# A change to a kernel

A Trainium2 kernel in Tile for eight cores. Each change is traced through the code before it is run; then its result is given, and at the end why.

## The inputs

From the reference program:

~~~python
D_MODEL = 1024
BATCH = 1
SEQ = 2048
DEPTH = 1
GRID_W = 64
N_HEADS = 8
N_KV_HEADS = 2
HEAD_DIM = 64
GQA_GROUP = N_HEADS // N_KV_HEADS
ATTN_WIDTH = N_HEADS * HEAD_DIM
KV_WIDTH = N_KV_HEADS * HEAD_DIM
LRU_WIDTH = D_MODEL - ATTN_WIDTH
LRU_BLOCKS = 8
LRU_BLOCK = LRU_WIDTH // LRU_BLOCKS
LRU_C = 8.0
LRU_CONV_W = 4
D_FF = 3 * D_MODEL
FFN_CONV_W = 3
Q_BLOCK = 128
ROPE_THETA = 10000.0
EPS = 1e-6
IN_WIDTH = ATTN_WIDTH + 2 * KV_WIDTH + 2 * LRU_WIDTH
kernel_name = "hymba_attn_rglru_convffn_encoder"
_drawn_inputs = setup_float32
def setup_float32(seed: int = 0) -> dict:
    key = jax.random.key(0)
    ks = jax.random.split(key, 32)
    f32 = jnp.float32
    def nrm(k, shape, scale):
        return jax.random.normal(k, shape, f32) * scale
    def gain(k, shape):
        return 1.0 + 0.02 * jax.random.normal(k, shape, f32)
    def lam_init(k):
        u = jax.random.uniform(k, (DEPTH, LRU_WIDTH), f32, 0.9, 0.999)
        a = u ** (1.0 / LRU_C)
        return jnp.log(a) - jnp.log1p(-a)
    L = DEPTH
    return {
        "x": jax.random.normal(ks[0], (BATCH, SEQ, D_MODEL), f32),
        "norm1_g": gain(ks[1], (L, D_MODEL)),
        "w_in": nrm(ks[2], (L, D_MODEL, IN_WIDTH), D_MODEL ** -0.5),
        "q_norm_g": gain(ks[3], (L, HEAD_DIM)),
        "k_norm_g": gain(ks[4], (L, HEAD_DIM)),
        "lru_conv_w": nrm(ks[5], (L, LRU_CONV_W, LRU_WIDTH), LRU_CONV_W ** -0.5),
        "lru_conv_b": nrm(ks[6], (L, LRU_WIDTH), 0.01),
        "wa_f": nrm(ks[7], (L, LRU_BLOCKS, LRU_BLOCK, LRU_BLOCK), LRU_BLOCK ** -0.5),
        "ba_f": nrm(ks[8], (L, LRU_BLOCKS, LRU_BLOCK), 0.01),
        "wx_f": nrm(ks[9], (L, LRU_BLOCKS, LRU_BLOCK, LRU_BLOCK), LRU_BLOCK ** -0.5),
        "bx_f": nrm(ks[10], (L, LRU_BLOCKS, LRU_BLOCK), 0.01),
        "lam_f": lam_init(ks[11]),
        "wa_b": nrm(ks[12], (L, LRU_BLOCKS, LRU_BLOCK, LRU_BLOCK), LRU_BLOCK ** -0.5),
        "ba_b": nrm(ks[13], (L, LRU_BLOCKS, LRU_BLOCK), 0.01),
        "wx_b": nrm(ks[14], (L, LRU_BLOCKS, LRU_BLOCK, LRU_BLOCK), LRU_BLOCK ** -0.5),
        "bx_b": nrm(ks[15], (L, LRU_BLOCKS, LRU_BLOCK), 0.01),
        "lam_b": lam_init(ks[16]),
        "w_out": nrm(ks[17], (L, D_MODEL, D_MODEL), D_MODEL ** -0.5),
        "norm2_g": gain(ks[18], (L, D_MODEL)),
        "w_up": nrm(ks[19], (L, D_MODEL, 2 * D_FF), D_MODEL ** -0.5),
        "up_conv_w": nrm(ks[20], (L, FFN_CONV_W, 2 * D_FF), FFN_CONV_W ** -0.5),
        "up_conv_b": nrm(ks[21], (L, 2 * D_FF), 0.01),
        "w_down": nrm(ks[22], (L, D_FF, D_MODEL), D_FF ** -0.5),
        "final_g": gain(ks[23], (D_MODEL,)),
    }
def setup_float32(seed=0):
    import zlib
    import numpy as np
    out = dict(_drawn_inputs(seed))
    spreads = {}
    factors = {'norm1_g': 4.126,
     'q_norm_g': 8.0,
     'k_norm_g': 8.0,
     'ba_f': 43.027,
     'bx_f': 40.27,
     'ba_b': 47.772,
     'bx_b': 43.629,
     'norm2_g': 11.763,
     'up_conv_b': 22.38,
     'final_g': 8.447}
    for name, (base, spread) in spreads.items():
        noise = np.random.default_rng([zlib.crc32(name.encode()), seed]).standard_normal(out[name].shape)
        drawn = base * np.exp(spread * noise) if base else spread * noise
        out[name] = __import__('jax').numpy.asarray(drawn.astype(out[name].dtype))
    for name, factor in factors.items():
        out[name] = (out[name] * factor).astype(out[name].dtype)
    return out
def setup_inputs():
    return {k: jnp.asarray(v).astype(jnp.bfloat16) for k, v in setup_float32(0).items()}
~~~

## The kernel

This version passes the check below. Parts that the changes do not touch are left out, as marked.

~~~python
import numpy as np
import concourse.bass as bass
import concourse.tile as tile
from concourse import mybir
from concourse.libnrt import PhysicalAddress, logical_to_physical_core_id
from concourse.masks import make_identity
from concourse.replica_groups import get_dma_mask_from_physical
F32, BF = mybir.dt.float32, mybir.dt.bfloat16
ACT = mybir.ActivationFunctionType
ALU = mybir.AluOpType
AX = mybir.AxisListType
EPS = 1e-6
GROUPS = [list(range(8))]
# ... lines 14 to 23 left out
def _rope_tables():
# ... lines 25 to 27 left out
    for half, pos in enumerate((t // 64, t % 64)):
        ang = pos.astype(np.float32)[:, None] * inv[None, :].astype(np.float32)
        o = half * 32
        cos[:, o:o + 16] = cos[:, o + 16:o + 32] = np.cos(ang)
        sin[:, o:o + 16], sin[:, o + 16:o + 32] = -np.sin(ang), np.sin(ang)
    return np.concatenate([cos, sin], axis=1)
# ... lines 34 to 38 left out
class _Peer:
    def __init__(self, arm, rank):
        base = arm.logical - arm.logical % 8
        phys = logical_to_physical_core_id(base + rank, arm.node_id_4)
# ... lines 43 to 59 stand in the diff
        p = _Peer(arm, 0)
        cc.remote_dma_fused([bass.RemoteDMATransfer(
            dma_engine_mask=p.mask, srcs=[src],
            dsts=[bass.Dst(dst_of(me), rid=p.rid, pnc=p.pnc, write_sem=sem.sem)])])
        if me == 0:
            base = arm.logical
            n = 0
            for r in range(8):
                phys = logical_to_physical_core_id(base + r, arm.node_id_4)
                n += bin(get_dma_mask_from_physical(phys, int(arm) % 128)).count("1")
            cc.wait_inc(sem, n, acquire=acquire)
def kernel(tc, ins, outs):
    nc = tc.nc
    out = outs[0]
    pid = nc.sync.partition_id()
    gpid = nc.gpsimd.partition_id()
    rope_c = nc.inline_tensor(_rope_tables(), name="rope_tab")
    mask_c = nc.inline_tensor(_halo_mask(), name="halo_mask")
    x2d, w_in2, w_out2 = ins["x"][0], ins["w_in"][0], ins["w_out"][0]
    w_up2, w_down2 = ins["w_up"][0], ins["w_down"][0]
    from contextlib import ExitStack
    with ExitStack() as st:
# ... lines 82 to 93 stand in the diff
        fgb = wts.tile([128, 1024], BF, name="fgb")
        mixT = wts.tile([128, 2050], BF, name="mixT")
        rcv2 = [wts.tile([128, 8, 130], BF, name=f"rcv2_{h}") for h in range(2)]
        w_up_sb, w_dn = [], []
        def chunk(j):
            pool = st.enter_context(tc.tile_pool(name=f"chunk{j}", bufs=1, reuse_waits="tile"))
            w_up_sb.append(pool.tile([128, 2, 8, 768], BF, name=f"w_up{j}"))
            w_dn.append(pool.tile([128, 6, 1024], BF, name=f"w_dn{j}"))
        def load_chunk(j):
            for e in range(2):
                c0 = j * 768 + e * 3072
                nc.sync.dma_start(out=w_up_sb[j][:, e], in_=w_up2[:, c0:c0 + 768].rearrange("(k p) c -> p k c", p=128))
            nc.sync.dma_start(out=w_dn[j][:], in_=w_down2[j * 768:j * 768 + 768].rearrange("(i p) d -> p i d", p=128))
# ... lines 107 to 134 stand in the diff
        crow = const.tile([96, 2, 128], BF, name="crow")
        lpr = const.tile([128, 4], BF, name="lp")
        wd = const.tile([64, 4], BF, name="wd")
        mask = const.tile([128, 4], F32, name="mask")
        bda = const.tile([128, 128], BF, name="bda")
        bdx = const.tile([128, 128], BF, name="bdx")
        nc.vector.memset(bda[:], 0.0)
        nc.vector.memset(bdx[:], 0.0)
# ... lines 143 to 150 stand in the diff
            nc.gpsimd.dma_start(out=lpr[pr, 2:3], in_=ins["lam_" + t][0:1, :].rearrange("o p -> p o"))
            nc.gpsimd.dma_start(out=lpr[pr, 0:1], in_=ins["ba_" + t][0].rearrange("o p -> p o"))
            nc.gpsimd.dma_start(out=lpr[pr, 1:2], in_=ins["bx_" + t][0].rearrange("o p -> p o"))
            nc.gpsimd.dma_start(out=lpr[pr, 3:4], in_=ins["lru_conv_b"][0:1, :].rearrange("o p -> p o"))
# ... lines 155 to 161 stand in the diff
        nc.vector.memset(mhalf[:], -0.5)
# ... lines 163 to 171 stand in the diff
        nc.vector.tensor_copy(wdf[:], wd[:])
        la = const.tile([128, 4], F32, name="la")
        nc.scalar.activation(la[:, 0:1], lpf[:, 2:3], ACT.Abs)
        nc.scalar.activation(la[:, 1:2], la[:, 0:1], ACT.Exp, scale=-1.0)
        nc.scalar.activation(la[:, 2:3], la[:, 1:2], ACT.Ln, bias=1.0)
        nc.vector.scalar_tensor_tensor(la[:, 3:4], lpf[:, 2:3], 0.0, la[:, 2:3], op0=ALU.min, op1=ALU.subtract)
        cl = const.tile([128, 4], F32, name="cl")
        nc.vector.tensor_scalar(cl[:, 0:1], la[:, 3:4], 4.0, None, op0=ALU.mult)
        nc.vector.tensor_scalar(cl[:, 1:2], la[:, 3:4], 8.0, None, op0=ALU.mult)
        nc.vector.tensor_scalar(cl[:, 2:4], lpf[:, 0:2], 0.5, None, op0=ALU.mult)
        lnh = const.tile([128, 1], F32, name="lnh")
        nc.vector.memset(lnh[:], float(np.log(0.5)))
        dg = const.tile([64, 4, 128], BF, name="dg")
        for j in range(4):
            for h in range(2):
                nc.vector.tensor_scalar(dg[:, j, h * 64:h * 64 + 64], ident[0:64, 0:64], wdf[:, j:j + 1], None, op0=ALU.mult)
        sel = const.tile([128, 2, 128], BF, name="sel")
# ... lines 189 to 292 stand in the diff
        gate(crow[0:1, 0, 0:1])
        for j in range(4):
            src = ins["up_conv_w"][0, j] if j < 3 else ins["up_conv_b"][0]
            nc.sync.dma_start(out=crow[(j % 2) * 48:(j % 2) * 48 + 48, j // 2], in_=src.rearrange("(k p) -> k p", p=128))
        gate(w_out_sb[0:1, 0, 0:1])
        gate(w_out_sb[64:65, 0, 0:1])
        for h in range(2):
            nc.sync.dma_start(out=w_out_sb[h * 64:h * 64 + 64], in_=w_out2[h * 512:h * 512 + 512].rearrange("(r p) d -> p r d", p=64))
        for h in range(2):
            gate(xres[0:1, h, 0:1])
            nc.sync.dma_start(out=xres[:, h], in_=x2d[bass.ds(pid * 128 + h * 1024, 128), :])
# ... lines 304 to 312 left out
        for h in range(2):
            base = gpid * 128 + h * 1024
            for e, row in enumerate(((base + 2047) % 2048, (base + 128) % 2048)):
# ... lines 316 to 329 stand in the diff
        R = lpool.tile([128, 2048], F32, name="R")
# ... lines 331 to 454 stand in the diff
        def misc(shape, dt=F32):
            return pmp.tile(list(shape), dt, name="misc")
        pg2 = misc([128, 8], BF)
        nc.tensor.transpose(pg2[:], grow2[:], ident[0:8, 0:8])
        nc.vector.tensor_copy(gT[:, 8:16], pg2[:])
        cT = const.tile([128, 2, 96], F32, name="cT")
        for j in range(2):
            pc = misc([128, 96], BF)
            nc.tensor.transpose(pc[:], crow[:, j], ident[0:96, 0:96])
            nc.vector.tensor_copy(cT[:, j], pc[:])
        xhalo = const.tile([128, 2, 2, 8], BF, name="xhalo")
        pxh = misc([128, 32], BF)
        nc.tensor.transpose(pxh[:], xhrow[:], ident[0:32, 0:32])
        nc.vector.tensor_copy(xhalo[:].rearrange("p h e k -> p (h e k)"), pxh[:])
        ff = st.enter_context(tc.tile_pool(name="ff", bufs=1, side="right"))
        ff3 = st.enter_context(tc.tile_pool(name="ff3", bufs=4, side="right"))
# ... lines 471 to 473 left out
        def inv_rms(src, junk, tag):
            ss = ff.tile([128, 1], F32, name=tag)
            nc.scalar.activation(junk, src, ACT.Square, accum_out=ss[:])
            nc.gpsimd.tensor_scalar(ss[:], ss[:], 1.0 / 1024, EPS, op0=ALU.mult, op1=ALU.add)
            nc.gpsimd.tensor_tensor(ss[:], ss[:], mhalf[:, 0:1], op=ALU.pow)
            return ss
        def project(h):
            rc = rcv2[h]
            for n in range(2):
                px = misc([128, 512])
                for r in range(8):
                    nc.tensor.matmul(px[:], rc[:, r, 1:129], w_out_sb[:, r, n * 512:n * 512 + 512], start=(r == 0), stop=(r == 7))
                nc.vector.tensor_tensor(x1[h][:, n * 512:n * 512 + 512], px[:], xres[:, h, n * 512:n * 512 + 512], op=ALU.add)
            ss = inv_rms(x1[h][:], fin[h][:], f"ssx{h}")
            pha = misc([128, 8, 2])
            for d in range(8):
                for r in range(8):
                    nc.tensor.matmul(pha[:, d], w_out_sb[:, r, d * 128:d * 128 + 128], rc[:, r, 0:130:129], start=(r == 0), stop=(r == 7))
            xh = ff.tile([128, 2, 8], F32, name=f"xh{h}")
            nc.vector.tensor_tensor(xh[:], pha[:].rearrange("p d e -> p e d"), xhalo[:, h], op=ALU.add)
            sqh = ff.tile([128, 16], F32, name=f"sqh{h}")
            nc.vector.tensor_tensor(sqh[:], xh[:].rearrange("p e d -> p (e d)"), xh[:].rearrange("p e d -> p (e d)"), op=ALU.mult)
            psh = misc([128, 16])
            nc.tensor.matmul(psh[:], ones_f[:], sqh[:], start=True, stop=True)
            rh = ff.tile([128, 2], F32, name=f"rh{h}")
            nc.vector.tensor_reduce(rh[:], psh[:].rearrange("p (e d) -> p e d", e=2), axis=AX.X, op=ALU.add)
            nc.gpsimd.tensor_scalar(rh[:], rh[:], 1.0 / 1024, EPS, op0=ALU.mult, op1=ALU.add)
            nc.gpsimd.tensor_tensor(rh[:], rh[:], mhalf[:], op=ALU.pow)
            nc.vector.tensor_scalar(fin[h][:], x1[h][:], ss[:], None, op0=ALU.mult)
            pt = misc([128, 8, 128], BF)
            for k in range(8):
                nc.tensor.transpose(pt[:, k], fin[h][:, k * 128:k * 128 + 128], ident[:])
            nc.vector.tensor_tensor(h2T[h][:, :, 1:129], pt[:], gT[:, 8:16, None].to_broadcast([128, 8, 128]), op=ALU.mult)
            nc.vector.tensor_tensor(rh[:], rh[:], mask[:, h * 2:h * 2 + 2], op=ALU.mult)
            for e in range(2):
                nc.vector.scalar_tensor_tensor(h2T[h][:, :, e * 129], xh[:, e], rh[:, e:e + 1], gT[:, 8:16], op0=ALU.mult, op1=ALU.mult)
        def ffn(h, hooks):
            pd = pdp.tile([128, 1024], F32, name="pd")
            live = {}
            def up(i):
                pu = pup.tile([128, 2, 256], F32, name="pu")
                us = []
                for e in range(2):
                    for k in range(8):
                        nc.tensor.matmul(pu[:, e, 0:130], w_up_sb[i // 6][:, e, k, (i % 6) * 128:(i % 6) * 128 + 128], h2T[h][:, k], start=(k == 0), stop=(k == 7))
                    us.append(pu[:, e, 0:130])
                ys = []
                for e in range(2):
                    f = e * 24 + i
                    u = us[e]
                    y = ff3.tile([128, 128], F32, name=f"y{e}", bufs=3)
                    nc.scalar.activation(y[:], u[:, 1:129], ACT.Identity, scale=cT[:, 0, 48 + f:49 + f], bias=cT[:, 1, 48 + f:49 + f])
                    ys.append(y)
                for e in range(2):
                    f = e * 24 + i
                    u, y = us[e], ys[e]
                    nc.vector.scalar_tensor_tensor(y[:], u[:, 0:128], cT[:, 0, f:f + 1], y[:], op0=ALU.mult, op1=ALU.add)
                    yb = ff3.tile([128, 128], BF, name=f"yb{e}")
                    nc.vector.scalar_tensor_tensor(yb[:], u[:, 2:130], cT[:, 1, f:f + 1], y[:], op0=ALU.mult, op1=ALU.add)
                    live[i, e] = yb
            def act(i):
                gg = ff3.tile([128, 128], BF, name="gg")
                nc.scalar.activation(gg[:], live[i, 0][:], ACT.Gelu_apprx_tanh)
                gm = ff3.tile([128, 128], BF, name="gm")
                nc.vector.tensor_tensor(gm[:], gg[:], live[i, 1][:], op=ALU.mult)
# ... lines 539 to 554 left out
            nc.vector.tensor_tensor(x2[:], pd[:], x1[h][:], op=ALU.add)
            ss = inv_rms(x2[:], fin[h][:], f"ssf{h}")
            nc.vector.scalar_tensor_tensor(fin[h][:], x2[:], ss[:], fgb[:], op0=ALU.mult, op1=ALU.mult)
        def gather(h, gat):
# ... lines 559 to 568 stand in the diff
~~~

## The check

Each version is built for the chip and then run in the instruction-level simulator with its race detector on. The run must end, and the outputs must be finite and agree with the reference within bounds. A version can fail by a data race, a semaphore race, a deadlock, NaN or inf, wrong values, a read of memory that it has not written, or a refusal by the build. The simulator fills memory that was never written with NaN and refuses most reads of bytes that still belong to an earlier tile. Tile gives a tile its slot at its first write; tiles of one tag take their slots in the order in which the code first writes them, while other ready work may be reordered; a deadlock over slots is found when the kernel is built.

## Change 1, to the kernel above

~~~diff
--- before.py
+++ after.py
@@ -43,17 +43,32 @@
         pa = PhysicalAddress.from_phys(phys, node_id=arm.node_id_4)
         self.rank, self.rid, self.pnc = rank, pa.rid, pa.pnc
         self.mask = get_dma_mask_from_physical(int(arm) % 128, phys)
-def _engine_masks(peers, per):
-    free, got = 0xFFFF, {}
-    for p in sorted(peers, key=lambda p: bin(p.mask).count("1")):
-        m = 0
-        for e in range(16):
-            if (free & p.mask) >> e & 1 and bin(m).count("1") < per:
-                m |= 1 << e
-        assert bin(m).count("1") == per, (hex(p.mask), hex(free))
-        free &= ~m
-        got[p.rank] = m
-    return got
+def _engine_masks(peers):
+    for per in (4, 2, 1):
+        free, got = 0xFFFF, {}
+        for p in sorted(peers, key=lambda p: bin(p.mask).count("1")):
+            m = 0
+            for e in range(16):
+                if (free & p.mask) >> e & 1 and bin(m).count("1") < per:
+                    m |= 1 << e
+            free &= ~m
+            got[p.rank] = m
+        if all(bin(m).count("1") == per for m in got.values()):
+            return got, per
+    raise AssertionError("no engines")
+def _exchange(tc, cc, sem, group_of, src_of, dst_of, acquire):
+    for arm in tc.SwitchCoreId([mybir.EngineType.Pool], n=256):
+        me = arm.logical % 8
+        ranks = group_of(me)
+        peers = [_Peer(arm, r) for r in ranks]
+        masks, per = _engine_masks(peers)
+        cc.remote_dma_fused([
+            bass.RemoteDMATransfer(
+                dma_engine_mask=masks[p.rank],
+                pieces=[([src], [bass.Dst(dst, rid=p.rid, pnc=p.pnc, write_sem=sem.sem)])
+                        for src, dst in zip(src_of(k), dst_of(ranks.index(me)))])
+            for k, p in enumerate(peers)])
+        cc.wait_inc(sem, per * len(ranks), acquire=acquire)
 def _gather_to_0(tc, cc, sem, src, dst_of, acquire):
     for arm in tc.SwitchCoreId([mybir.EngineType.Pool], n=256):
         me = arm.logical % 8
@@ -82,12 +97,20 @@
         const = st.enter_context(tc.tile_pool(name="const", bufs=1))
         wts = st.enter_context(tc.tile_pool(name="wts", bufs=1))
         pst = ExitStack()
-        psum = pst.enter_context(tc.tile_pool(name="psum", bufs=3, space=bass.MemoryType.PSUM))
-        psmall = pst.enter_context(tc.tile_pool(name="psmall", bufs=2, space=bass.MemoryType.PSUM))
-        def big(dt=F32, shape=(128, 1024)):
-            return psum.tile(list(shape), dt, name="big")
-        def small(shape, dt=F32):
-            return psmall.tile(list(shape), dt, name="small")
+        P = bass.MemoryType.PSUM
+        mxp = pst.enter_context(tc.tile_pool(name="mxp", bufs=2, space=P))
+        exq = pst.enter_context(tc.tile_pool(name="exq", bufs=3, space=P))
+        smp = pst.enter_context(tc.tile_pool(name="smp", bufs=1, space=P))
+        smt = smp.tile([128, 4, 128], F32, name="smt")
+        sm_next = [0]
+        def mx():
+            return mxp.tile([128, 1024], F32, name="mx")
+        def ex(dt=F32):
+            return exq.tile([128, 512 if dt == F32 else 1024], dt, name="ex")
+        def sm(shape):
+            i = sm_next[0] % 4
+            sm_next[0] += 1
+            return smt[0:shape[0], i, 0:shape[1]]
         w_out_sb = wts.tile([128, 8, 1024], BF, name="w_out_sb")
         xres = wts.tile([128, 2, 1024], BF, name="xres")
         xhrow = wts.tile([32, 128], BF, name="xhrow")
@@ -107,28 +130,28 @@
         chunk(0)
         attx = ExitStack()
         att = attx.enter_context(tc.tile_pool(name="att", bufs=1, side="right"))
-        rcvq = att.tile([128, 8, 640], BF, name="rcvq")
-        rcvl = att.tile([128, 8, 256], BF, name="rcvl")
+        rcvq = att.tile([128, 4, 1280], BF, name="rcvq")
+        rcvl = att.tile([128, 4, 512], BF, name="rcvl")
         qaug = att.tile([65, 2048], BF, name="qaug")
         kaug = att.tile([65, 2048], BF, name="kaug")
         vaug = att.tile([128, 16, 65], BF, name="vaug")
         mcol = att.tile([128, 16], BF, name="mcol")
         ap2 = attx.enter_context(tc.tile_pool(name="ap2", bufs=2, side="right"))
-        ptp = attx.enter_context(tc.tile_pool(name="ptp", bufs=12, side="right"))
+        ptp = attx.enter_context(tc.tile_pool(name="ptp", bufs=24, side="right"))
         ph1 = ExitStack()
         p1 = ph1.enter_context(tc.tile_pool(name="p1", bufs=1, side="right"))
-        x_sb = p1.tile([128, 2, 1024], BF, name="x_sb")
-        wq_sb = p1.tile([128, 8, 768], BF, name="wq_sb")
-        wl_sb = p1.tile([128, 8, 1024], BF, name="wl_sb")
-        for a in range(2):
-            nc.sync.dma_start(out=x_sb[:, a], in_=x2d[bass.ds(pid * 256 + a * 128, 128), :])
-        def load_in(dst, c0, c1):
-            for hf in range(2):
-                nc.sync.dma_start(out=dst[:, hf * 4:hf * 4 + 4], in_=w_in2[hf * 512:hf * 512 + 512, c0:c1].rearrange("(k p) c -> p k c", p=128))
+        x_sb = p1.tile([128, 4, 1024], BF, name="x_sb")
+        wq_sb = p1.tile([128, 8, 384], BF, name="wq_sb")
+        wl_sb = p1.tile([128, 8, 512], BF, name="wl_sb")
+        r0 = pid % 4 * 512
+        for a in range(4):
+            nc.sync.dma_start(out=x_sb[:, a], in_=x2d[bass.ds(r0 + a * 128, 128), :])
+        def load_in(dst, c0, n, src):
+            nc.sync.dma_start(out=dst[:, :, c0:c0 + n], in_=w_in2[:, bass.ds(src, n)].rearrange("(k p) c -> p k c", p=128))
         nc.scalar.preload_act_table_set("natural_log_exp_and_others")
         ident = const.tile([128, 128], BF, name="ident")
         make_identity(nc, ident[:])
-        rope = p1.tile([128, 2, 128], F32, name="rope")
+        rope = p1.tile([128, 4, 128], F32, name="rope")
         g2 = p1.tile([128, 2, 64], BF, name="g2")
         grow = const.tile([8, 128], BF, name="grow")
         grow2 = const.tile([8, 128], BF, name="grow2")
@@ -143,8 +166,10 @@
         nc.scalar.dma_start(out=grow[:], in_=ins["norm1_g"][0].rearrange("(k p) -> k p", p=128))
         nc.scalar.dma_start(out=g2[:, 0], in_=ins["q_norm_g"][0:1, :].partition_broadcast(128))
         nc.scalar.dma_start(out=g2[:, 1], in_=ins["k_norm_g"][0:1, :].partition_broadcast(128))
-        nc.sync.dma_start(out=rope[:], in_=rope_c[bass.ds(pid * 256, 256), :].rearrange("(a p) d -> p a d", p=128))
-        load_in(wq_sb, 0, 768)
+        nc.sync.dma_start(out=rope[:], in_=rope_c[bass.ds(r0, 512), :].rearrange("(a p) d -> p a d", p=128))
+        load_in(wq_sb, 0, 256, pid // 4 * 256)
+        load_in(wq_sb, 256, 64, 512 + pid // 4 * 64)
+        load_in(wq_sb, 320, 64, 640 + pid // 4 * 64)
         nc.sync.dma_start(out=grow2[:], in_=ins["norm2_g"][0].rearrange("(k p) -> k p", p=128))
         for h, t in enumerate("fb"):
             pr = slice(h * 64, h * 64 + 64)
@@ -155,7 +180,8 @@
             nc.sync.dma_start(out=bda[pr, pr], in_=ins["wa_" + t][0, 0])
             nc.sync.dma_start(out=bdx[pr, pr], in_=ins["wx_" + t][0, 0])
         nc.sync.dma_start(out=wd[:], in_=ins["lru_conv_w"][0].rearrange("j p -> p j"))
-        load_in(wl_sb, 768, 1792)
+        load_in(wl_sb, 0, 256, 768 + pid // 4 * 256)
+        load_in(wl_sb, 256, 256, 1280 + pid // 4 * 256)
         eps_t = const.tile([128, 1], F32, name="eps_t")
         nc.vector.memset(eps_t[:], EPS)
         mhalf = const.tile([128, 2], F32, name="mhalf")
@@ -163,9 +189,9 @@
         ones_f = const.tile([128, 128], F32, name="ones_f")
         nc.vector.memset(ones_f[:], 1.0)
         gT = const.tile([128, 16], F32, name="gT")
-        pg = small([128, 8], BF)
-        nc.tensor.transpose(pg[:], grow[0:8], ident[0:8, 0:8])
-        nc.vector.tensor_copy(gT[:, 0:8], pg[:])
+        pg = sm([128, 8])
+        nc.tensor.matmul(pg, grow[:], ident[0:8, 0:8], start=True, stop=True)
+        nc.vector.tensor_copy(gT[:, 0:8], pg)
         lpf = const.tile([128, 4], F32, name="lpf")
         nc.vector.tensor_copy(lpf[:], lpr[:])
         wdf = const.tile([64, 4], F32, name="wdf")
@@ -189,104 +215,94 @@
         nc.vector.memset(sel[:], 0.0)
         nc.vector.tensor_copy(sel[0:64, 0, 64:128], ident[0:64, 0:64])
         nc.vector.tensor_copy(sel[64:128, 1, 64:128], ident[64:128, 64:128])
-        CS = p1.tile([128, 2, 2, 640], F32, name="CS")
-        CSs = p1.tile([128, 2, 2, 2, 64], F32, name="CSs")
+        CSs = p1.tile([128, 4, 2, 2, 64], F32, name="CSs")
+        CS = p1.tile([128, 4, 2, 320], F32, name="CS")
         for w in range(2):
             sc = (0.125, 1.0)[w]
-            nc.vector.scalar_tensor_tensor(CSs[:, :, 0, w], rope[:, :, 0:64], sc, g2[:, w, None].to_broadcast([128, 2, 64]).rearrange("p a d -> p a d"), op0=ALU.mult, op1=ALU.mult)
-            for a in range(2):
+            nc.vector.scalar_tensor_tensor(CSs[:, :, 0, w], rope[:, :, 0:64], sc, g2[:, w, None].to_broadcast([128, 4, 64]), op0=ALU.mult, op1=ALU.mult)
+            for a in range(4):
                 for e in range(2):
                     nc.vector.scalar_tensor_tensor(
                         CSs[:, a, 1, w].rearrange("p (u v i) -> p u v i", u=2, v=2)[:, :, e],
                         rope[:, a, 64:128].rearrange("p (u v i) -> p u v i", u=2, v=2)[:, :, e], sc,
                         g2[:, w].rearrange("p (u v i) -> p u v i", u=2, v=2)[:, :, 1 - e], op0=ALU.mult, op1=ALU.mult)
-        for a in range(2):
+        for a in range(4):
             for c in range(2):
-                for w, (h0, h1) in enumerate(((0, 8), (8, 10))):
-                    nc.gpsimd.tensor_copy(CS[:, a, c, h0 * 64:h1 * 64].rearrange("p (h d) -> p h d", d=64), CSs[:, a, c, w, None].to_broadcast([128, h1 - h0, 64]))
-        ss1 = p1.tile([128, 2], F32, name="ss1")
-        rs1 = p1.tile([128, 2], F32, name="rs1")
-        h_sb = p1.tile([128, 2, 1024], BF, name="h_sb")
-        hT = p1.tile([128, 8, 256], BF, name="hT")
-        for a in range(2):
-            nc.scalar.activation(h_sb[:, a], x_sb[:, a], ACT.Square, accum_out=ss1[:, a:a + 1])
+                nc.gpsimd.tensor_copy(CS[:, a, c, 0:256].rearrange("p (h d) -> p h d", d=64), CSs[:, a, c, 0, None].to_broadcast([128, 4, 64]))
+                nc.gpsimd.tensor_copy(CS[:, a, c, 256:320], CSs[:, a, c, 1])
+        ss1 = p1.tile([128, 4], F32, name="ss1")
+        rs1 = p1.tile([128, 4], F32, name="rs1")
+        h_sb = p1.tile([128, 4, 1024], BF, name="h_sb")
+        hT = p1.tile([128, 8, 512], BF, name="hT")
+        for a in range(4):
+            if a % 2:
+                nc.vector.scalar_tensor_tensor(h_sb[:, a], x_sb[:, a], 1.0, x_sb[:, a], op0=ALU.mult, op1=ALU.mult, accum_out=ss1[:, a:a + 1])
+            else:
+                nc.scalar.activation(h_sb[:, a], x_sb[:, a], ACT.Square, accum_out=ss1[:, a:a + 1])
+        for a in range(4):
             nc.scalar.activation(rs1[:, a:a + 1], ss1[:, a:a + 1], ACT.Ln, scale=1.0 / 1024, bias=eps_t[:])
             nc.scalar.activation(rs1[:, a:a + 1], rs1[:, a:a + 1], ACT.Exp, scale=-0.5)
             nc.vector.tensor_scalar(h_sb[:, a], x_sb[:, a], rs1[:, a:a + 1], None, op0=ALU.mult)
-        for a in range(2):
-            pT = small((128, 8, 128), BF)
-            for k in range(8):
-                nc.tensor.transpose(pT[:, k], h_sb[:, a, k * 128:k * 128 + 128], ident[:])
-            nc.vector.tensor_tensor(hT[:, :, a * 128:a * 128 + 128], pT[:], gT[:, 0:8, None].to_broadcast([128, 8, 128]), op=ALU.mult)
-        sndq = p1.tile([128, 8, 256], BF, name="sndq")
-        sndkv = p1.tile([128, 2, 384], BF, name="sndkv")
-        sndl = p1.tile([128, 8, 256], BF, name="sndl")
-        t1 = p1.tile([128, 2, 640], F32, name="t1")
-        t2 = p1.tile([128, 2, 640], F32, name="t2")
-        sq = p1.tile([128, 2, 640], F32, name="sq")
-        ssh = p1.tile([128, 20], F32, name="ssh")
-        qk = p1.tile([128, 2, 10, 2, 64], BF, name="qk")
-        pzs = []
-        for a in range(2):
-            pz = big()
-            pzs.append(pz)
-            for (c0, c1) in ((0, 512), (512, 768)):
+        for kp in range(4):
+            pT = ex(BF)
+            for e in range(2):
+                k = kp * 2 + e
+                for a in range(4):
+                    nc.tensor.transpose(pT[:, e * 512 + a * 128:e * 512 + a * 128 + 128], h_sb[:, a, k * 128:k * 128 + 128], ident[:])
+            nc.scalar.activation(hT[:, kp * 2], pT[:, 0:512], ACT.Copy, scale=gT[:, kp * 2:kp * 2 + 1])
+            nc.vector.tensor_scalar(hT[:, kp * 2 + 1], pT[:, 512:1024], gT[:, kp * 2 + 1:kp * 2 + 2], None, op0=ALU.mult)
+        sndq = p1.tile([128, 4, 512], BF, name="sndq")
+        sndkv = p1.tile([128, 768], BF, name="sndkv")
+        sndl = p1.tile([128, 4, 512], BF, name="sndl")
+        t1 = p1.tile([128, 4, 320], F32, name="t1")
+        t2 = p1.tile([128, 4, 320], F32, name="t2")
+        sq = p1.tile([128, 4, 320], F32, name="sq")
+        ssh = p1.tile([128, 4, 5], F32, name="ssh")
+        qk = p1.tile([128, 4, 5, 2, 64], BF, name="qk")
+        for ap in range(2):
+            pz = mx()
+            for a in (ap * 2, ap * 2 + 1):
+                z = pz[:, a % 2 * 512:a % 2 * 512 + 384]
                 for k in range(8):
-                    nc.tensor.matmul(pz[:, c0:c1], hT[:, k, a * 128:a * 128 + 128], wq_sb[:, k, c0:c1], start=(k == 0), stop=(k == 7))
-            nc.scalar.activation(sq[:, a], pz[:, 0:640], ACT.Square)
-            nc.scalar.copy(sndkv[:, :, 256 + a * 64:320 + a * 64], pz[:, 640:768].rearrange("p (g d) -> p g d", g=2))
-            nc.vector.tensor_tensor(t1[:, a], pz[:, 0:640], CS[:, a, 0], op=ALU.mult)
-            nc.vector.tensor_tensor(t2[:, a].rearrange("p (h v i) -> p h v i", v=2, i=16),
-                                    pz[:, 0:640].rearrange("p (h v i) -> p h v i", v=2, i=16)[:, :, ::-1],
-                                    CS[:, a, 1].rearrange("p (h v i) -> p h v i", v=2, i=16), op=ALU.mult)
-        nc.vector.tensor_reduce(ssh[:], sq[:].rearrange("p a (h d) -> p (a h) d", d=64), axis=AX.X, op=ALU.add)
-        nc.scalar.activation(ssh[:], ssh[:], ACT.Ln, scale=1.0 / 64, bias=eps_t[:])
-        nc.scalar.activation(ssh[:], ssh[:], ACT.Exp, scale=-0.5)
-        for a in range(2):
-            nc.vector.tensor_tensor(t1[:, a], t1[:, a], t2[:, a], op=ALU.add)
-            nc.vector.tensor_tensor(qk[:, a, :, 0], t1[:, a].rearrange("p (h d) -> p h d", d=64),
-                                    ssh[:, a * 10:a * 10 + 10, None].to_broadcast([128, 10, 64]), op=ALU.mult)
-            nc.gpsimd.tensor_copy(qk[:, a, :, 1], qk[:, a, :, 0])
-        for v in range(2):
-            for j2 in range(2):
-                px = big(F32, (128, 2, 256))
-                for j in range(2):
-                    c0 = v * 512 + (j2 * 2 + j) * 128
-                    for k in range(8):
-                        nc.tensor.matmul(px[:, j], wl_sb[:, k, c0:c0 + 128], hT[:, k], start=(k == 0), stop=(k == 7))
-                for o in range(2):
-                    dst = sndl[v * 64:v * 64 + 64].rearrange("p (j o) f -> p j o f", o=2)[:, j2 * 2:j2 * 2 + 2, o]
-                    nc.scalar.copy(dst, px[o * 64:o * 64 + 64])
-        def exchange(src_pieces, dst_of, sem, cc, acquire):
-            for arm in tc.SwitchCoreId([mybir.EngineType.Pool], n=256):
-                me = arm.logical % 8
-                peers = [_Peer(arm, r) for r in range(8)]
-                masks = _engine_masks(peers, 2)
-                cc.remote_dma_fused([
-                    bass.RemoteDMATransfer(
-                        dma_engine_mask=masks[p.rank],
-                        pieces=[([src], [bass.Dst(dst, rid=p.rid, pnc=p.pnc, write_sem=sem.sem)])
-                                for src, dst in zip(src_pieces(p.rank), dst_of(me))])
-                    for p in peers])
-            cc.wait_inc(sem, 16, acquire=acquire)
+                    nc.tensor.matmul(z, hT[:, k, a * 128:a * 128 + 128], wq_sb[:, k], start=(k == 0), stop=(k == 7))
+                nc.scalar.activation(sq[:, a], z[:, 0:320], ACT.Square)
+                nc.scalar.copy(sndkv[:, 512 + a * 64:576 + a * 64], z[:, 320:384])
+                nc.vector.tensor_tensor(t1[:, a], z[:, 0:320], CS[:, a, 0], op=ALU.mult)
+                nc.vector.tensor_tensor(t2[:, a].rearrange("p (h v i) -> p h v i", v=2, i=16),
+                                        z[:, 0:320].rearrange("p (h v i) -> p h v i", v=2, i=16)[:, :, ::-1],
+                                        CS[:, a, 1].rearrange("p (h v i) -> p h v i", v=2, i=16), op=ALU.mult)
+                nc.gpsimd.tensor_tensor(t1[:, a], t1[:, a], t2[:, a], op=ALU.add)
+            sl = slice(ap * 2, ap * 2 + 2)
+            nc.vector.tensor_reduce(ssh[:, sl].rearrange("p a h -> p (a h)"), sq[:, sl].rearrange("p a (h d) -> p (a h) d", d=64), axis=AX.X, op=ALU.add)
+            nc.scalar.activation(ssh[:, sl], ssh[:, sl], ACT.Ln, scale=1.0 / 64, bias=eps_t[:])
+            nc.scalar.activation(ssh[:, sl], ssh[:, sl], ACT.Exp, scale=-0.5)
+            for a in (ap * 2, ap * 2 + 1):
+                nc.vector.tensor_tensor(qk[:, a, :, 0], t1[:, a].rearrange("p (h d) -> p h d", d=64),
+                                        ssh[:, a, :, None].to_broadcast([128, 5, 64]), op=ALU.mult)
+                nc.gpsimd.tensor_copy(qk[:, a, :, 1], qk[:, a, :, 0])
         nc.gpsimd.memset(mixT[:, 0:1], 0.0)
         nc.gpsimd.memset(mixT[:, 2049:2050], 0.0)
         nc.gpsimd.memset(kaug[64:65, :], 1.0)
         nc.gpsimd.memset(vaug[:, :, 64:65], 1.0)
+        def half(me):
+            return [me // 4 * 4 + k for k in range(4)]
+        def xryr(v):
+            for j in range(2):
+                px = ex()
+                for k in range(8):
+                    nc.tensor.matmul(px[:], wl_sb[:, k, v * 256 + j * 128:v * 256 + j * 128 + 128], hT[:, k], start=(k == 0), stop=(k == 7))
+                for o in range(2):
+                    nc.scalar.copy(sndl[v * 64:v * 64 + 64, j * 2 + o], px[o * 64:o * 64 + 64])
         with tc.collective(replica_groups=GROUPS, shared_outs=[rcvl[:], rcvq[:]], sems=2) as cc:
-            exchange(lambda r: [sndl[:, r]], lambda me: [rcvl[:, me]], cc.sems[0], cc, [rcvl[:]])
-            pqs = [small((128, 4, 256), BF) for _ in range(2)]
-            for c in range(8):
-                for a in range(2):
-                    nc.tensor.transpose(pqs[c // 4][:, c % 4, a * 128:a * 128 + 128], qk[:, a, c].rearrange("p e d -> p (e d)"), ident[:])
-                if c % 4 == 3:
-                    nc.vector.tensor_copy(sndq[:, c - 3:c + 1], pqs[c // 4][:])
-            pk = small((128, 2, 256), BF)
-            for g in range(2):
-                for a in range(2):
-                    nc.tensor.transpose(pk[:, g, a * 128:a * 128 + 128], qk[:, a, 8 + g].rearrange("p e d -> p (e d)"), ident[:])
-            nc.vector.tensor_copy(sndkv[:, :, 0:256], pk[:])
-            exchange(lambda r: [sndq[:, r], sndkv[:, r // 4]], lambda me: [rcvq[:, me, 0:256], rcvq[:, me, 256:640]], cc.sems[1], cc, [rcvq[:]])
+            for c in (4, 0, 1, 2, 3):
+                pq = ex(BF)
+                for a in range(4):
+                    nc.tensor.transpose(pq[:, a * 128:a * 128 + 128], qk[:, a, c].rearrange("p e d -> p (e d)"), ident[:])
+                nc.vector.tensor_copy(sndkv[:, 0:512] if c == 4 else sndq[:, c], pq[:, 0:512])
+            _exchange(tc, cc, cc.sems[0], half, lambda k: [sndq[:, k], sndkv[:]], lambda j: [rcvq[:, j, 0:512], rcvq[:, j, 512:1280]], [rcvq[:]])
+            xryr(0)
+            xryr(1)
+            _exchange(tc, cc, cc.sems[1], half, lambda k: [sndl[:, k]], lambda j: [rcvl[:, j]], [rcvl[:]])
         ph1.close()
         def gate(dst):
             nc.gpsimd.tensor_copy(dst, rcvq[0:1, 0, 0:1])
@@ -316,14 +332,13 @@
                 nc.gpsimd.dma_start(out=xhrow[(h * 2 + e) * 8:(h * 2 + e) * 8 + 8], in_=x2d[bass.ds(row, 1), :].rearrange("o (k p) -> (o k) p", p=128))
         nc.gpsimd.dma_start(out=mask[:], in_=mask_c[bass.ds(gpid, 1), :].partition_broadcast(128))
         nc.gpsimd.dma_start(out=fgb[:], in_=ins["final_g"][None, :].partition_broadcast(128))
+        ET = mybir.EngineType
+        ms = ExitStack()
+        ms.enter_context(tc.manual_schedule(engines={ET.PE, ET.Activation, ET.DVE}))
         lr = ExitStack()
         lpool = lr.enter_context(tc.tile_pool(name="lru", bufs=1, side="right"))
         xrp = lpool.tile([64, 2052], BF, name="xrp")
-        nc.vector.memset(xrp[:, 0:2], 0.0)
-        nc.vector.memset(xrp[:, 2050:2052], 0.0)
-        nc.vector.tensor_copy(xrp[:, 2:2050].rearrange("p (r t) -> p r t", r=8), rcvl[0:64])
         gy = lpool.tile([128, 2048], BF, name="gy")
-        nc.scalar.activation(gy[64:128], rcvl[64:128].rearrange("p r t -> p (r t)"), ACT.Gelu_apprx_tanh)
         xc = lpool.tile([128, 2048], BF, name="xc")
         xc_rev = xc[64:128, ::-1]
         Aa = lpool.tile([128, 2048], F32, name="A")
@@ -331,124 +346,167 @@
         U = lpool.tile([128, 2048], F32, name="U")
         I_ = lpool.tile([128, 2048], BF, name="I_")
         H = lpool.tile([128, 2048], BF, name="H")
-        for hh in range(2):
-            pc = big()
+        Hb = H[:, ::-1]
+        nc.gpsimd.memset(xrp[:, 0:2], 0.0)
+        nc.gpsimd.memset(xrp[:, 2050:2052], 0.0)
+        nc.gpsimd.tensor_copy(xrp[:, 2:2050].rearrange("p (r t) -> p r t", r=4), rcvl[0:64])
+        def hs(hh):
+            return slice(hh * 1024, hh * 1024 + 1024)
+        def lru_gelu():
+            nc.scalar.activation(gy[64:128], rcvl[64:128].rearrange("p r t -> p (r t)"), ACT.Gelu_apprx_tanh)
+        def lru_conv(hh):
+            pc = mx()
             for n in range(2):
                 t0 = hh * 1024 + n * 512
                 for j in range(4):
                     nc.tensor.matmul(pc[:, n * 512:n * 512 + 512], dg[:, j], xrp[:, t0 + j:t0 + j + 512], start=(j == 0), stop=(j == 3))
-            nc.vector.tensor_scalar(xc[0:64, hh * 1024:hh * 1024 + 1024], pc[0:64], lpf[0:64, 3:4], None, op0=ALU.add)
-            nc.scalar.activation(xc_rev[:, hh * 1024:hh * 1024 + 1024], pc[64:128], ACT.Identity, bias=lpf[64:128, 3:4])
-        for hh in range(2):
-            hs = slice(hh * 1024, hh * 1024 + 1024)
+            nc.vector.tensor_scalar(xc[0:64, hs(hh)], pc[0:64], lpf[0:64, 3:4], None, op0=ALU.add)
+            nc.scalar.activation(xc_rev[:, hs(hh)], pc[64:128], ACT.Identity, bias=lpf[64:128, 3:4])
+        def lru_gate(hh):
             for w, (dst, b) in enumerate(((R, 2), (I_, 3))):
-                pr = big()
+                pr = mx()
                 for n in range(2):
                     t0 = hh * 1024 + n * 512
                     nc.tensor.matmul(pr[:, n * 512:n * 512 + 512], (bda, bdx)[w][:], xc[:, t0:t0 + 512], start=True, stop=True)
-                nc.scalar.activation(dst[:, hs], pr[:], ACT.Tanh, scale=0.5, bias=cl[:, b:b + 1])
-        nc.vector.tensor_copy(qaug[0:64].rearrange("p (r t) -> p r t", r=8), rcvq[0:64, :, 0:256])
-        nc.vector.tensor_copy(kaug[0:64].rearrange("p (r t) -> p r t", r=8), rcvq[0:64, :, 256:512])
-        nc.gpsimd.tensor_copy(vaug[:, :, 0:64].rearrange("p (r a) d -> p r a d", a=2), rcvq[:, :, 512:640].rearrange("p r (a d) -> p r a d", a=2))
-        def max_pass(q0, nq):
-            for qt in range(q0, q0 + nq):
-                m2 = ap2.tile([128, 2], F32, name="m2")
-                for hh in range(2):
-                    ps = big()
-                    for n in range(2):
-                        rp = slice(n * 64, n * 64 + 64)
-                        r0 = hh * 4 + n * 2
-                        nc.tensor.matmul(ps[:, n * 512:n * 512 + 512],
-                                         rcvq[rp, qt // 2, (qt % 2) * 128:(qt % 2) * 128 + 128],
-                                         rcvq[rp, r0:r0 + 2, 256:512], start=True, stop=True)
-                    nc.vector.tensor_reduce(m2[:, hh:hh + 1], ps[:], axis=AX.X, op=ALU.max)
-                nc.vector.tensor_reduce(mcol[:, qt:qt + 1], m2[:], axis=AX.X, op=ALU.max, negate=True)
-            pm = small([1, 512], BF)
-            for q in range(nq):
-                nc.tensor.transpose(pm[:, q * 128:q * 128 + 128], mcol[:, q0 + q:q0 + q + 1], ident[:])
-            nc.vector.tensor_copy(qaug[64:65, q0 * 128:(q0 + nq) * 128], pm[:, 0:nq * 128])
-        def exp_pass(q0, nq):
-            w = nq * 128
-            per = 512 // w
-            PT = []
-            for k0 in range(0, 16, 2 * per):
-                ps = big()
-                for n in range(2):
-                    for i in range(per):
-                        kt = k0 + n * per + i
-                        nc.tensor.matmul(ps[:, n * 512 + i * w:n * 512 + i * w + w], kaug[:, kt * 128:kt * 128 + 128],
-                                         qaug[:, q0 * 128:q0 * 128 + w], start=True, stop=True)
-                pt = ptp.tile([128, 2, 512], BF, name="PT")
-                nc.scalar.activation(pt[:, :, 0:per * w], ps[:].rearrange("p (a q) -> p a q", a=2)[:, :, 0:per * w], ACT.Exp)
-                PT.append(pt)
-            def get(kt, q):
-                o = (kt % per) * w + q * 128
-                return PT[kt // (2 * per)][:, (kt // per) % 2, o:o + 128]
-            return get
-        def av_pass(q0, nq, get):
-            for q in range(nq):
-                po = small([128, 65])
-                for kt in range(16):
-                    nc.tensor.matmul(po[:], get(kt, q), vaug[:, kt], start=(kt == 0), stop=(kt == 15))
-                rc = ap2.tile([128, 1], F32, name="rc")
-                nc.vector.reciprocal(rc[:], po[:, 64:65])
-                ao = ap2.tile([128, 64], BF, name="ao")
-                nc.vector.tensor_scalar(ao[:], po[:, 0:64], rc[:], None, op0=ALU.mult)
-                pt = small([64, 128], BF)
-                nc.tensor.transpose(pt[:], ao[:], ident[:])
-                t0 = 1 + (q0 + q) * 128
-                nc.vector.tensor_copy(mixT[0:64, t0:t0 + 128], pt[:])
-        blocks = [(0, 4), (4, 4), (8, 1), (9, 4), (13, 3)]
-        max_pass(*blocks[0])
-        tc.keep_in_program_order(nc.scalar.preload_act_table_set("natural_log_exp_and_others"))
-        nc.scalar.activation(Aa[:], R[:], ACT.Exp, scale=cl[:, 0:1], bias=cl[:, 0:1])
-        nc.scalar.activation(R[:], R[:], ACT.Exp, scale=cl[:, 1:2], bias=cl[:, 1:2])
-        nc.vector.tensor_scalar(I_[:], I_[:], 1.0, None, op0=ALU.add)
-        nc.gpsimd.tensor_tensor(U[:], I_[:], xc[:], op=ALU.mult)
-        nc.vector.tensor_scalar(R[:], R[:], 1.0 - 2.0 ** -23, None, op0=ALU.min)
-        nc.scalar.activation(R[:], R[:], ACT.Ln, scale=-1.0, bias=1.0)
-        nc.scalar.activation(R[:], R[:], ACT.Exp, scale=0.5, bias=lnh[:])
-        nc.gpsimd.memset(R[:, 0:1], 0.5)
-        nc.gpsimd.tensor_tensor(U[:], U[:], R[:], op=ALU.mult)
-        g0 = exp_pass(*blocks[0])
-        max_pass(*blocks[1])
-        nc.vector.tensor_tensor_scan(H[:], Aa[:], U[:], 0.0, op0=ALU.mult, op1=ALU.add)
-        av_pass(*blocks[0], g0)
-        g1 = exp_pass(*blocks[1])
-        Hb = H[:, ::-1]
-        for hh in range(2):
-            ph = big()
+                nc.scalar.activation(dst[:, hs(hh)], pr[:], ACT.Tanh, scale=0.5, bias=cl[:, b:b + 1])
+        def lru_a(hh):
+            nc.scalar.activation(R[:, hs(hh)], R[:, hs(hh)], ACT.Exp, scale=cl[:, 1:2], bias=cl[:, 1:2])
+            nc.vector.tensor_scalar(R[:, hs(hh)], R[:, hs(hh)], 1.0 - 2.0 ** -23, None, op0=ALU.min)
+            nc.vector.tensor_scalar(I_[:, hs(hh)], I_[:, hs(hh)], 1.0, None, op0=ALU.add)
+            nc.gpsimd.tensor_tensor(U[:, hs(hh)], I_[:, hs(hh)], xc[:, hs(hh)], op=ALU.mult)
+        def lru_a0(hh):
+            nc.scalar.activation(Aa[:, hs(hh)], R[:, hs(hh)], ACT.Exp, scale=cl[:, 0:1], bias=cl[:, 0:1])
+        def lru_mult(hh):
+            nc.scalar.activation(R[:, hs(hh)], R[:, hs(hh)], ACT.Ln, scale=-1.0, bias=1.0)
+            nc.scalar.activation(R[:, hs(hh)], R[:, hs(hh)], ACT.Exp, scale=0.5, bias=lnh[:])
+            if hh == 0:
+                nc.gpsimd.memset(R[:, 0:1], 0.5)
+            nc.gpsimd.tensor_tensor(U[:, hs(hh)], U[:, hs(hh)], R[:, hs(hh)], op=ALU.mult)
+        def lru_scan(hh):
+            nc.vector.tensor_tensor_scan(H[:, hs(hh)], Aa[:, hs(hh)], U[:, hs(hh)], H[:, 1023:1024] if hh else 0.0, op0=ALU.mult, op1=ALU.add)
+        def lru_out(hh):
+            ph = mx()
             for n in range(2):
                 t0 = hh * 1024 + n * 512
                 nc.tensor.matmul(ph[:, n * 512:n * 512 + 512], sel[:, 0], H[:, t0:t0 + 512], start=True, stop=False)
                 nc.tensor.matmul(ph[:, n * 512:n * 512 + 512], sel[:, 1], Hb[:, t0:t0 + 512], start=False, stop=True)
-            nc.vector.tensor_tensor(mixT[64:128, 1 + hh * 1024:1025 + hh * 1024], ph[64:128], gy[64:128, hh * 1024:hh * 1024 + 1024], op=ALU.mult)
+            nc.vector.tensor_tensor(mixT[64:128, 1 + hh * 1024:1025 + hh * 1024], ph[64:128], gy[64:128, hs(hh)], op=ALU.mult)
+        nc.gpsimd.tensor_copy(vaug[:, :, 0:64].rearrange("p (r a) d -> p r a d", a=4), rcvq[:, :, 1024:1280].rearrange("p r (a d) -> p r a d", a=4))
+        def augment():
+            nc.vector.tensor_copy(qaug[0:64].rearrange("p (r t) -> p r t", r=4), rcvq[0:64, :, 0:512])
+            nc.vector.tensor_copy(kaug[0:64].rearrange("p (r t) -> p r t", r=4), rcvq[0:64, :, 512:1024])
+        def max_tile(qt):
+            m2 = ap2.tile([128, 2], F32, name="m2")
+            for hh in range(2):
+                ps = mx()
+                for n in range(2):
+                    rp = slice(n * 64, n * 64 + 64)
+                    nc.tensor.matmul(ps[:, n * 512:n * 512 + 512], rcvq[rp, qt // 4, qt % 4 * 128:qt % 4 * 128 + 128],
+                                     rcvq[rp, hh * 2 + n, 512:1024], start=True, stop=True)
+                nc.vector.tensor_reduce(m2[:, hh:hh + 1], ps[:], axis=AX.X, op=ALU.max)
+            nc.vector.tensor_reduce(mcol[:, qt:qt + 1], m2[:], axis=AX.X, op=ALU.max, negate=True)
+        def max_row(qt):
+            pm = sm([1, 128])
+            nc.tensor.matmul(pm, mcol[:, qt:qt + 1], ident[:], start=True, stop=True)
+            nc.vector.tensor_copy(qaug[64:65, qt * 128:qt * 128 + 128], pm)
+        PTs = {}
+        def exp_part(b, lo, hi):
+            q0, nq = blocks[b]
+            w = nq * 128
+            per = 512 // w
+            for k0 in range(lo, hi, per):
+                ps = ex()
+                for i in range(per):
+                    kt = k0 + i
+                    nc.tensor.matmul(ps[:, i * w:i * w + w], kaug[:, kt * 128:kt * 128 + 128], qaug[:, q0 * 128:q0 * 128 + w], start=True, stop=True)
+                pt = ptp.tile([128, 512], BF, name="PT")
+                nc.scalar.activation(pt[:, 0:per * w], ps[:, 0:per * w], ACT.Exp)
+                for i in range(per):
+                    PTs[b, k0 + i] = (pt, i * w)
+        def av_tile(b, q):
+            q0, nq = blocks[b]
+            po = sm([128, 65])
+            for kt in range(16):
+                pt, o = PTs[b, kt]
+                nc.tensor.matmul(po, pt[:, o + q * 128:o + q * 128 + 128], vaug[:, kt], start=(kt == 0), stop=(kt == 15))
+            rc = ap2.tile([128, 1], F32, name="rc")
+            nc.vector.reciprocal(rc[:], po[:, 64:65])
+            ao = ap2.tile([128, 64], BF, name="ao")
+            nc.vector.tensor_scalar(ao[:], po[:, 0:64], rc[:], None, op0=ALU.mult)
+            return ao
+        def av_out(b, q, ao):
+            pt = sm([64, 128])
+            nc.tensor.matmul(pt, ao[:], ident[:], start=True, stop=True)
+            t0 = 1 + (blocks[b][0] + q) * 128
+            nc.scalar.copy(mixT[0:64, t0:t0 + 128], pt)
+        def av(b, qs):
+            for q in qs:
+                av_out(b, q, av_tile(b, q))
+        blocks = [(0, 2), (2, 4), (6, 3), (9, 4), (13, 3)]
+        def mix_exchange(h, cc):
+            _exchange(tc, cc, cc.sems[h], lambda me: list(range(8)),
+                      lambda r: [mixT[:, h * 1024 + r * 128:h * 1024 + r * 128 + 130]], lambda j: [rcv2[h][:, j]], [rcv2[h][:]])
+        def M(*qts):
+            for qt in qts:
+                max_tile(qt)
+                if qt:
+                    max_row(qt - 1)
+        M(0, 1, 2)
+        augment()
+        exp_part(0, 0, 8)
+        M(3)
+        exp_part(0, 8, 16)
+        M(4)
+        lru_gelu()
+        lru_conv(0)
+        lru_conv(1)
+        M(5)
+        lru_gate(0)
+        M(6)
+        lru_gate(1)
+        nc.scalar.preload_act_table_set("natural_log_exp_and_others")
+        lru_a0(0)
+        lru_a(0)
+        lru_a0(1)
+        lru_a(1)
+        exp_part(1, 0, 4)
+        M(7)
+        av(0, (0, 1))
+        lru_mult(0)
+        lru_mult(1)
+        exp_part(1, 4, 10)
+        M(8)
+        exp_part(1, 10, 16)
+        M(9)
+        lru_scan(0)
+        exp_part(2, 0, 8)
+        lru_scan(1)
+        av(1, (0, 1))
+        exp_part(2, 8, 16)
+        lru_out(0)
+        av(1, (2, 3))
+        lru_out(1)
+        M(10)
+        av(2, (0, 1, 2))
+        with tc.collective(replica_groups=GROUPS, shared_outs=[r[:] for r in rcv2], sems=2) as cc:
+            mix_exchange(0, cc)
+            M(11, 12, 13)
+            exp_part(3, 0, 8)
+            M(14)
+            exp_part(3, 8, 16)
+            M(15)
+            max_row(15)
+            av(3, (0, 1, 2, 3))
+            exp_part(4, 0, 16)
+            av(4, (0, 1, 2))
+            mix_exchange(1, cc)
         lr.close()
         chunk(2)
         load_chunk(2)
-        max_pass(*blocks[2])
-        g2 = exp_pass(*blocks[2])
-        av_pass(*blocks[1], g1)
-        max_pass(*blocks[3])
-        av_pass(*blocks[2], g2)
-        g3 = exp_pass(*blocks[3])
-        max_pass(*blocks[4])
-        def mix_exchange(h, cc):
-            def sl(r):
-                t0 = h * 1024 + r * 128
-                return [mixT[:, t0:t0 + 130]]
-            exchange(sl, lambda me: [rcv2[h][:, me]], cc.sems[h], cc, [rcv2[h][:]])
-        with tc.collective(replica_groups=GROUPS, shared_outs=[r[:] for r in rcv2], sems=2) as cc:
-            mix_exchange(0, cc)
-            av_pass(*blocks[3], g3)
-            g4 = exp_pass(*blocks[4])
-            av_pass(*blocks[4], g4)
-            mix_exchange(1, cc)
         attx.close()
         pst.close()
         chunk(3)
         load_chunk(3)
-        P = bass.MemoryType.PSUM
         pdp = st.enter_context(tc.tile_pool(name="pdp", bufs=1, space=P, reuse_waits="tile"))
         pup = st.enter_context(tc.tile_pool(name="pup", bufs=4, space=P, reuse_waits="tile"))
         pmp = st.enter_context(tc.tile_pool(name="pmp", bufs=2, space=P, reuse_waits="tile"))
@@ -559,10 +617,9 @@
             with tc.collective(replica_groups=GROUPS, shared_outs=[gat], sems=1, stream=f"gather{h}") as cc:
                 _gather_to_0(tc, cc, cc.sems[0], fin[h][:], lambda me: gat[:, me], [gat])
             nc.sync.dma_start(out=out[0, h * 1024:h * 1024 + 1024, :].rearrange("(r p) d -> p r d", p=128), in_=gat)
-        ET = mybir.EngineType
-        with tc.manual_schedule(engines={ET.PE, ET.Activation, ET.DVE}):
-            project(0)
-            ffn(0, {12: lambda: project(1)})
-            gather(0, w_out_sb[:])
-            ffn(1, {})
+        project(0)
+        ffn(0, {12: lambda: project(1)})
+        gather(0, w_out_sb[:])
+        ffn(1, {})
+        ms.close()
         gather(1, w_up_sb[0][:].rearrange("p e k c -> p (e k c)")[:, 0:8192].rearrange("p (r d) -> p r d", r=8))
~~~

### Trace

1. The diff, hunk by hunk.
 - `_engine_masks` searches `per` in 4, 2, 1; new `_exchange` sends to `group_of(me)` and waits `per * len(ranks)`.
 - PSUM pools: `mxp` (2 × [128,1024] F32), `exq` (3 × one bank), `smp` (one tile `smt`, four column slots used in turn).
 - Attention tiles: `rcvq` [128,4,1280], `rcvl` [128,4,512]; `ptp` goes from 12 to 24 buffers, its tile from [128,2,512] to [128,512].
 - Phase 1: 512 tokens by half the columns per core; weight loads, `CS`, norm, q/k/v, send buffers.
 - Exchanges run among four ranks on `sems[0]` and `sems[1]`.
 - LRU and attention are cut into functions under `manual_schedule` for PE, Activation and DVE, with a new `blocks` list and hand-written order.
 - The tail moves inside the same manual schedule, closed by `ms.close()`.

2. Engine masks and counts. With eight ranks, per=4 would need 32 of 16 engines, so the search moves to 2, and 2*8=16 equals the old wait. With four ranks, per=4 gives 4*4=16. Could the pieces change the count? The old two-piece exchange also waited for 16 with two engines per peer, so an increment counts engines and not pieces. Could two cores choose different `per`? The masks come from functions that are not printed; the printed lines do not settle this, so it stays a small risk.

3. PSUM space. `mx` is 4 KiB, two banks, times 2 = 4 banks. `ex` is 512 F32 or 1024 BF, 2 KiB either way, times 3 = 3 banks. `smt` is 4*128*4 = 2048 bytes, one bank. The total is 8 of 8. It fits.

4. `smt` sharing a bank. Could another `start=True` clear the bits of an open group? The Trainium skill's PSUM page says that a first matmul clears the bits of the whole bank on its quadrants. The sole multi-matmul group there is `po` in `av_tile`, 16 matmuls with no other `sm` write between them in the code, and PE is in manual order. `av_out` and `max_row` are single matmuls. Other slots keep their data when bits are cleared. This closes.

5. Column and token indices. For pid 5: `pid // 4 * 256` = 256 selects q heads 4 to 7, 512+64 is k head 1, 640+64 is v head 1, which matches a GQA group of 4. Tokens start at 5 % 4 * 512 = 512. It sends `sndq[:, k]` to rank 4+k and lands at `rcvq[:, 1]`, tokens 512 to 1023. `max_tile(15)` reads `rcvq[rp, 3, 384:512]`, and keys `hh * 2 + n` cover 0 to 3. V sits at 512+a*64 in `sndkv`, so at 1024+a*64 in `rcvq`, which is what the `vaug` copy reads. All are consistent.

6. SBUF in phase 1, per partition: `x_sb` +4 KiB, `wq_sb` −6, `wl_sb` −8, `rope` +1, `CSs` +2, `h_sb` +4, `hT` +4; `CS`, `t1`, `t2`, `sq`, `qk` and the send buffers are unchanged in size. Growth is about 1 KiB. `ptp` is 24 × 1 KiB against 12 × 2 KiB, the same. The new matmul "transposes" (`mcol`, `ao`, `grow` against `ident`) write F32 into PSUM, which is legal.

7. `PT` slots. The tiles per block follow from `per = 512 // w` with `w = nq * 128`. Block 0 is (0,2): w=256, per=2, 8 tiles. Block 1 is (2,4): w=512, per=1, 16 tiles. Block 2 is (6,3): w=384, 512//384=1, 16 tiles. Blocks 3 and 4 also take 16 each. The tag `PT` has 24 slots. First trips: `exp_part(0, 0, 8)` and `exp_part(0, 8, 16)` take 4+4=8 slots; `exp_part(1, 0, 4)` brings it to 12. `av(0, (0, 1))` reads every block 0 tile for the last time, leaving 4 live.

8. Middle trips: `exp_part(1, 4, 10)` brings it to 10 and `exp_part(1, 10, 16)` to 16. `exp_part(2, 0, 8)` adds 8 tiles, giving 24 live: all 16 of block 1 and the first 8 of block 2. Next comes `av(1, (0, 1))`. Does it free any block 1 slot? Each block 1 tile holds all four query columns, since `av_tile` reads `pt[:, o + q * 128:o + q * 128 + 128]` for q = 0 to 3. After q = 0 and 1 the tiles still have readers at q = 2 and 3. No slot is freed.

9. The next line is `exp_part(2, 8, 16)`, needing 8 more slots with none free. The calls that free block 1 are in `av(1, (2, 3))`, placed after `lru_out(0)`. Can the queues get past this? Activation, in manual order, reaches `nc.scalar.activation(pt[:, 0:per * w], ps[:, 0:per * w], ACT.Exp)` for kt=8 and must wait for a block 1 tile to be released. The earliest release comes with the q=3 matmuls of `av_tile(1, 3)` on PE.

10. PE, also in manual order, issues the scores for kt=8, 9 and 10 into the three `ex` slots. The score for kt=11 needs the `ex` slot of kt=8, which is freed only when the stalled Exp has read it. PE therefore stops at kt=11, ahead of `lru_out(0)` and `av(1, (2, 3))`. Activation waits for PE's later AV matmuls, and PE waits for Activation's Exp: a closed cycle.

11. Could reordering break it? `ms.enter_context(tc.manual_schedule(engines={ET.PE, ET.Activation, ET.DVE}))` is entered before these calls and `ms.close()` comes at the very end, so both engines keep code order. Even with unlimited `ex` slots, Activation would meet `exp_part(2, 8, 16)` before the `nc.scalar.copy` of `av_out(1, 2)`; here the `ex` limit of 3 against 8 scores is what shuts PE first.

12. Remaining places. The scan split carries `H[:, 1023:1024]` as initial value, with the first half written before. `R[:, 0:1]` is set to 0.5 after its Exp and before the multiply. `lru_a0` reads `R` before `lru_a` overwrites it. These hold.

13. Weighing. The slot cycle is certain on every schedule, because counts and engine orders are fixed by the text, and slot deadlocks appear when the kernel is built, ahead of any simulated value. The unseen mask function is only a possible fault. The forecast is a deadlock at the first `PT` tile of `exp_part(2, 8, 16)`.

Verdict before the run: it deadlocks (chance of passing: 4 in 100).

### Result

The version deadlocked.

~~~text
concourse.bass_interp.DeadlockException: Deadlock detected!
Tile PT_1971 (needed by I-1972, InstActivation from kernel.py::423) is waiting for a slot of tag 'PT' (without tag= or offset=, a tile's tag is its name) of pool 'ptp' (bufs=24); all of that tag's slots are held by PT_1742, PT_1746, PT_1750, PT_1754, PT_1821, PT_1825, PT_1829, PT_1833, PT_1837, PT_1841, PT_1857, PT_1861, PT_1865, PT_1869, PT_1873, PT_1877, PT_1894, PT_1898, PT_1902, PT_1906, PT_1910, PT_1914, PT_1918, PT_1922.
Tile ex_1981 (needed by I-1982, InstMatmult from kernel.py::421) is waiting for a slot of tag 'ex' (without tag= or offset=, a tile's tag is its name) of pool 'exq' (bufs=3); all of that tag's slots are held by ex_1969, ex_1973, ex_1977.
If the tiles on a line above must be live at the same time, raise bufs= for their tag or give some of them another tag.
Core 0, ins I-1976, InstActivation from kernel.py::423 deadlocked waiting for instruction I-1972, InstActivation from kernel.py::423 to start in instruction I-1976
Core 0, ins I-1980, InstActivation from kernel.py::423 deadlocked waiting for instruction I-1976, InstActivation from kernel.py::423 to start in instruction I-1980
Core 0, ins I-1984, InstActivation from kernel.py::423 deadlocked waiting for instruction I-1982, InstMatmult from kernel.py::421 to complete in instruction I-1984
Core 0, ins I-1986, InstMatmult from kernel.py::421 deadlocked waiting for instruction I-1982, InstMatmult from kernel.py::421 to start in instruction I-1986
Core 0, ins I-1988, InstActivation from kernel.py::423 deadlocked waiting for instruction I-1986, InstMatmult from kernel.py::421 to complete in instruction I-1988
Core 0, ins I-1990, InstMatmult from kernel.py::421 deadlocked waiting for instruction I-1986, InstMatmult from kernel.py::421 to start in instruction I-1990
Core 0, ins I-1992, InstActivation from kernel.py::423 deadlocked waiting for instruction
~~~

## Trying a fix

Steps 8 to 10 found this: `PT_1971`, needed by I-1972, is the kt=8 tile of `exp_part(2, 8, 16)`; the 24 held are blocks 1 and 2. `ex_1981`, needed by I-1982, is kt=11's score. The last block 1 readers must precede that call. The message is cut.

~~~diff
--- before.py
+++ after.py
@@ -483,7 +483,7 @@
         lru_scan(1)
         av(1, (0, 1))
-        exp_part(2, 8, 16)
         lru_out(0)
         av(1, (2, 3))
+        exp_part(2, 8, 16)
         lru_out(1)
         M(10)
~~~

After `av(1, (2, 3))` all 16 block 1 tiles are released, so 8 `PT` slots are held and the moved call brings them to 16. `av(2, (0, 1, 2))` then empties them, and blocks 3 and 4 each need 16 of 24. No space or send order changes, and `max_row(8)` still comes earlier. The remaining risk is a fault hidden so far, chiefly unequal `per` values between cores from the unprinted mask function, or a race in the new exchanges. Chance of passing: 83 in 100.

The patched version failed with a semaphore race.

~~~text
concourse.bass_interp.WorkerRaceCondition: Worker process crashed during simulation: 5 (exit code 1), 6 (exit code 1), 7 (exit code 1), 8 (exit code 1)
Worker 5 raised bass_rust.SemaphoreRace: core 2 (I-2135) increments semaphore 255:monotonic_255 from 16 to 18 and is ordered neither after Pool (I-447)'s wait for it >= 16 nor after core 6 (I-410) (incremented it to 2), core 3 (I-410) (incremented it to 4), core 7 (I-410) (incremented it to 6), core 2 (I-410) (incremented it to 8), core 0 (I-410) (incremented it to 10), core 1 (I-410) (incremented it to 12), core 4 (I-410) (incremented it to 14), core 5 (I-410) (incremented it to 16), which that wait counted: on hardware it may land first and be what that wait saw instead.
(The other workers' errors are in this exception's `raised`, and on stderr.)
~~~

### A second try, on top of the first

The slot deadlock is gone; a semaphore race it hid now shows. On semaphore 255, Pool's wait (I-447) counts 2 from each of eight cores' I-410, 16 in all. Core 2's I-2135 makes 18, ordered after neither that wait nor those eight. Likely these are the ready signals of the first collective over `GROUPS`, then of the mix one, sharing one counter. The change's `half` set this off: data now comes only from four ranks, so core 2 no longer hears from the other half before signalling again, as the old eight-rank exchange made it. A repair must order the later signals or count them elsewhere. Waiting on a half's own data cannot supply that order. Both gathers already name a `stream` each; giving the mix collective its own keeps the half exchange.

~~~diff
--- before.py
+++ after.py
@@ -489,5 +489,5 @@
         M(10)
         av(2, (0, 1, 2))
-        with tc.collective(replica_groups=GROUPS, shared_outs=[r[:] for r in rcv2], sems=2) as cc:
+        with tc.collective(replica_groups=GROUPS, shared_outs=[r[:] for r in rcv2], sems=2, stream="mix") as cc:
             mix_exchange(0, cc)
             M(11, 12, 13)
~~~

If each stream has its own ready counter, as the two gathers suggest, core 2's second signal can no longer stand in for one of the 16 that I-447 counts. Each of the four collectives printed then has a stream to itself. Byte counts and the sends stay unchanged. What remains is that the meaning of `stream` is read from its printed use only, and that the data semaphores of the two exchanges could show a like race if they share slots. Chance of passing: 74 in 100.

The patched version passed the check.

The run confirms both cures, in the simulator and not on a chip: the first try's order removed the slot cycle, and the second, differing only in `stream="mix"`, removed the race. The half exchange stays. Given up is issuing `exp_part(2, 8, 16)` before `lru_out(0)` and `av(1, (2, 3))`. That the increments were ready signals, and that a stream has its own counter, was inferred; the pass fits both.

## Why change 1 failed

A slot of a tag returns only after its tile's last reader, by Tile's release step, and `tc.manual_schedule` lets no queue of the engines it lists bring that reader forward. Before the change, `blocks[0]` and `blocks[1]` took eight `PT` tiles each. `av_pass(*blocks[0], g0)` stood before `exp_pass(*blocks[1])`, and `blocks[2]` added only two tiles before `av_pass(*blocks[1], g1)`, so the code order needed at most 10 of the 12 slots. The attention calls also stood outside any manual schedule.

The second fault lies in the exchange. For a wait for at least a count, a further increment is safe when it is ordered after the wait, or after the increments that the wait counted. Before the change every rank sent to all eight in phase 1, so a core that went on from its received data had heard from every core. Called as here, `cc.wait_inc` by itself holds no engine; later accesses to the acquired buffers wait for the count, such as the Pool copies of `gate` and `vaug` that read `rcvq`. Through waits for that count the next round of increments got its order. With `half` it hears from four, and a core of one half can count again while a core of the other half has not finished its wait. A separate stream keeps the later increments off the counted semaphore; that they are the collectives' ready signals is likely, not printed.

On a chip. The build stops while the instructions are being ordered, so no program exists and nothing reaches a chip.

The trace in hindsight. The forecast of a deadlock was right, and steps 8 to 10 decided it. Step 11's remark about unlimited `ex` slots was not run and does not carry the finding. The trace did not ask what the move from eight ranks to four does to the order between the halves, which was the second fault. Step 13's unseen mask function was not it: the patched version leaves `_engine_masks` and the `per * len(ranks)` wait unchanged, which settles that doubt for the simulator, as it does the space and shape checks of steps 3, 5 and 6.

To carry over. When manually ordered code writes tiles of one tag, count the live tiles at each first write, and take as released only those whose last reader can run without waiting for that write, on its own queue or through another. When an exchange shrinks to fewer ranks, ask which later signals relied on hearing from all of them.
